# A change to a kernel

A Trainium2 kernel in Tile for eight cores. Each change is traced through the code before it is run; then its result is given, and at the end why.

## The inputs

From the reference program:

~~~python
D_MODEL = 1024
BATCH = 1
SEQ = 256
DEPTH = 1
DEC_BATCH = 1
DEC_SEQ = 512
PAST_LEN = 128
PLE_DIM = 256
N_ATTN_HEADS = 8
ATTN_HEAD_DIM = 64
ATTN_WIDTH = N_ATTN_HEADS * ATTN_HEAD_DIM
DILATED_PATTERNS = ((128, 1), (512, 4), (2048, 16))
REL_BUCKETS = 32
REL_MAX_DISTANCE = 1024
SSD_HEADS = 8
SSD_HEAD_DIM = 64
SSD_INNER = SSD_HEADS * SSD_HEAD_DIM
SSD_GROUPS = 2
SSD_STATE = 128
SSD_CONV = 5
SSD_CHUNK = 128
CONV_DIM = SSD_INNER + 2 * SSD_GROUPS * SSD_STATE
MIX_WIDTH = ATTN_WIDTH + SSD_INNER
IN_PROJ = 3 * ATTN_WIDTH + SSD_INNER + CONV_DIM + 2 * SSD_HEADS
PROJ_SPLITS = (ATTN_WIDTH, 2 * ATTN_WIDTH, 3 * ATTN_WIDTH, 3 * ATTN_WIDTH + SSD_INNER, 3 * ATTN_WIDTH + SSD_INNER + CONV_DIM)
N_EXPERTS = 16
EXPERT_FF = 2816
CAPACITY_FACTOR = 2
EPS = 1e-6
kernel_name = 'hybrid_dilated_ssd_expert_choice_encoder'
_drawn_inputs = setup_float32
def setup_float32(seed: int = 0) -> dict:
    key = jax.random.key(0)
    ks = jax.random.split(key, 24)
    f32 = jnp.float32
    nrm = lambda k, shape, scale: jax.random.normal(k, shape, f32) * scale
    gain = lambda k, shape: 1.0 + 0.05 * jax.random.normal(k, shape, f32)
    dt0 = jnp.exp(jax.random.uniform(ks[10], (DEPTH, 2, SSD_HEADS), f32, math.log(1e-3), math.log(1e-1)))
    return {
        'x_prompt': nrm(ks[0], (BATCH, SEQ, D_MODEL), 1.0),
        'x_sample': nrm(ks[1], (DEC_BATCH, DEC_SEQ, D_MODEL), 1.0),
        'p_prompt': nrm(ks[2], (DEPTH, BATCH, SEQ, PLE_DIM), 1.0),
        'p_sample': nrm(ks[3], (DEPTH, DEC_BATCH, DEC_SEQ, PLE_DIM), 1.0),
        'rel_bias': nrm(ks[4], (REL_BUCKETS, N_ATTN_HEADS), 0.2),
        'g_mix': gain(ks[5], (DEPTH, D_MODEL)),
        'w_in': nrm(ks[6], (DEPTH, D_MODEL, IN_PROJ), D_MODEL ** -0.5),
        'conv_w': nrm(ks[7], (DEPTH, SSD_CONV, CONV_DIM), SSD_CONV ** -0.5),
        'conv_b': nrm(ks[8], (DEPTH, CONV_DIM), 0.02),
        'dt_bias': dt0 + jnp.log(-jnp.expm1(-dt0)),
        'a_log': jnp.log(jax.random.uniform(ks[9], (DEPTH, 2, SSD_HEADS), f32, 1.0, 16.0)),
        'd_skip': gain(ks[11], (DEPTH, SSD_HEADS)),
        'g_ssd': gain(ks[12], (DEPTH, SSD_INNER)),
        'w_out': nrm(ks[13], (DEPTH, MIX_WIDTH, D_MODEL), MIX_WIDTH ** -0.5),
        'g_ffn': gain(ks[14], (DEPTH, D_MODEL)),
        'w_router': nrm(ks[15], (DEPTH, D_MODEL, N_EXPERTS), D_MODEL ** -0.5),
        'w_gate': nrm(ks[16], (DEPTH, N_EXPERTS, D_MODEL, EXPERT_FF), D_MODEL ** -0.5),
        'w_up': nrm(ks[17], (DEPTH, N_EXPERTS, D_MODEL, EXPERT_FF), D_MODEL ** -0.5),
        'w_down': nrm(ks[18], (DEPTH, N_EXPERTS, EXPERT_FF, D_MODEL), EXPERT_FF ** -0.5),
        'g_pg': gain(ks[19], (DEPTH, D_MODEL)),
        'w_pg': nrm(ks[20], (DEPTH, D_MODEL, D_MODEL), D_MODEL ** -0.5),
        'w_ple': nrm(ks[21], (DEPTH, PLE_DIM, D_MODEL), PLE_DIM ** -0.5),
        'g_ple': gain(ks[22], (DEPTH, D_MODEL)),
        'g_final': gain(ks[23], (D_MODEL,)),
    }
def setup_float32(seed=0):
    import zlib
    import numpy as np
    out = dict(_drawn_inputs(seed))
    spreads = {}
    factors = {'rel_bias': 3.078, 'd_skip': 2.88, 'g_pg': 7.25, 'g_ple': 2.845, 'conv_b': 3.048}
    for name, (base, spread) in spreads.items():
        noise = np.random.default_rng([zlib.crc32(name.encode()), seed]).standard_normal(out[name].shape)
        drawn = base * np.exp(spread * noise) if base else spread * noise
        out[name] = __import__('jax').numpy.asarray(drawn.astype(out[name].dtype))
    for name, factor in factors.items():
        out[name] = (out[name] * factor).astype(out[name].dtype)
    return out
def setup_inputs():
    return {k: jnp.asarray(v).astype(jnp.bfloat16) for k, v in setup_float32(0).items()}
~~~

## The kernel

This version passes the check below. Parts that the changes do not touch are left out, as marked.

~~~python
import math
from contextlib import ExitStack
import ml_dtypes
import numpy as np
import concourse.bass as bass
from concourse import mybir
from concourse.replica_groups import PhysicalAddress, get_dma_mask_from_physical, logical_to_physical_core_id
BF = mybir.dt.bfloat16
F32 = mybir.dt.float32
ALU = mybir.AluOpType
ACT = mybir.ActivationFunctionType
AX = mybir.AxisListType
ALL = ("core_a", "core_b", "hbm")
GROUPS = [list(range(8))]
EPS = 1e-6
NEG = -30000.0
BASE = 16384
SLOT = 4096
def input_shard_spec():
    return {
        "p_prompt": (None, None, ALL, None),
        "p_sample": (None, None, ALL, None),
        "rel_bias": (None, ALL),
        "dt_bias": (None, None, ALL),
        "a_log": (None, None, ALL),
        "d_skip": (None, ALL),
        "w_gate": (None, ALL, None, None),
        "w_up": (None, ALL, None, None),
        "w_down": (None, ALL, None, None),
    }
def _bucket(rel):
    n = np.abs(rel)
    large = 8 + (np.log(np.maximum(n, 1) / 8) / math.log(1024 / 8) * 8).astype(np.int32)
    large = np.minimum(large, 15)
    return (np.where(rel > 0, 16, 0) + np.where(n < 8, n, large)).astype(np.int32)
def _consts():
    p = np.arange(128)
    ident = np.eye(128)
    tie = np.where(p[None, :] < p[:, None], -2e-38, 0.0)
    blk = np.tile(np.arange(4)[None], (128, 1))
    tri_incl = (p[:, None] <= p[None, :]).astype(np.float64)
    iota = np.tile(np.arange(96)[None], (128, 1))
    cbf = np.concatenate([ident, ident[::-1], tri_incl, iota, blk, tie], 1)
    d = np.arange(1024) - 511
    cnt = (np.abs(d) <= 64).astype(int)
    cnt = cnt + ((d % 4 == 0) & (np.abs(d) <= 256)) + ((d % 16 == 0) & (np.abs(d) <= 1024))
    oh = np.zeros((33, 1024))
    oh[_bucket(d), np.arange(1024)] = 1.0
    oh[:, cnt == 0] = 0
    oh[32] = np.where(cnt > 0, np.log(np.maximum(cnt, 1)), NEG)
    return cbf.astype(ml_dtypes.bfloat16), oh.astype(ml_dtypes.bfloat16)
def kernel(tc, ins, outs):
    nc = tc.nc
    PE, V, S, G, SP = nc.tensor, nc.vector, nc.scalar, nc.gpsimd, nc.sync
    cbf_np, oh_np = _consts()
    cbf_d = nc.inline_tensor(cbf_np, name="cbf_d")
    oh_d = nc.inline_tensor(oh_np, name="oh_d")
    hank_d = nc.dram_tensor("hank_d", [1, 1024], BF)
    pid = SP.partition_id()
    vid = V.partition_id()
    grp = pid // 4
    w_in = ins["w_in"][0]
    wg_d, wu_d, wd_d = ins["w_gate"][0], ins["w_up"][0], ins["w_down"][0]
    with tc.sbuf_pool(name="arena", bufs=1) as ar, tc.psum_pool(name="ps", bufs=1) as pp, ExitStack() as regions:
        def after(i, j):
            tc.add_manual_dep(i.ins, j.ins.name, NOSYNC, reason="order")
        def region(*engines):
            regions.close()
            regions.enter_context(tc.manual_schedule(engines={mybir.EngineType.SP, mybir.EngineType.Pool, *engines}))
        ACTE, PEE, DVEE = mybir.EngineType.Activation, mybir.EngineType.PE, mybir.EngineType.DVE
        region()
        count = [0]
        def at(off, shape, dt, name):
            count[0] += 1
            assert off % 32 == 0
            return ar.tile(shape, dt, name=name, tag=f"{name}_{count[0]}", offset=off)
        class Region:
            def __init__(self, off, size):
                self.off, self.end = off, off + size
            def __call__(self, shape, dt, name):
                n = int(np.prod(shape[1:])) * (2 if dt == BF else 4)
                n = -(-n // 32) * 32
                o = self.off
                self.off += n
                assert self.off <= self.end, (name, self.off - self.end)
                return at(o, shape, dt, name)
        NOSYNC = mybir.DependencyInfo(mybir.DependencyClass.NoSync, mybir.DependencyReason.DATA)
        def slot(i):
            return BASE + i * SLOT
        def ps(tag, dt=F32):
            shape = [128, 8, 128] if dt == BF else [128, 512]
            return pp.tile(shape, dt, name=tag, tag=tag, bufs=1 if tag in ("ac", "tp") else 2)
        K = Region(0, BASE)
        cbf = K([128, 1380], BF, "cbf")
        cf = K([128, 512], F32, "cf")
        ones_ = K([128, 128], BF, "ones")
        ones = ones_[:]
        ident, jx, tri_ib = (cbf[:, i * 128:(i + 1) * 128] for i in range(3))
        iota, blkc, tie = cbf[:, 384:480], cbf[:, 480:484], cbf[:, 484:996]
        mf, mb = cbf[:, 996:1124], cbf[:, 1124:1252]
        identf, tri_i, tri_s, onesf = (cf[:, i * 128:(i + 1) * 128] for i in range(4))
        nones_ = K([128, 1], BF, "nones")
        nones = nones_[:]
        epsc = K([128, 1], F32, "epsc")[:, 0:1]
        x1 = K([96, 1024], F32, "x1")
        affo = K([96, 16], F32, "affo")
        xeT = K([128, 2, 8, 96], BF, "xeT")
        x1Tg = K([128, 8, 96], F32, "x1Tg")
        gcol = K([128, 4, 8], BF, "gcol")
        gff = K([128, 8], F32, "gff")
        gpf = K([128, 8], F32, "gpf")
        scf = K([64, 1], F32, "scf")
        rst = K([128, 8], F32, "rst")
        half = K([128, 1], F32, "half")
        rkr = K([96, 8, 2], F32, "rkr")
        last = []
        def wload(tile_ap, src):
            i = SP.dma_start(out=tile_ap, in_=src)
            if len(last) >= 4:
                tc.add_manual_dep(
                    i.ins, last[-4].ins.name,
                    mybir.DependencyInfo(mybir.DependencyClass.Sync, mybir.DependencyReason.DATA),
                    reason="short dma queue")
            last.append(i)
            return i
# ... lines 126 to 137 left out
        def issue(n):
            while n and order:
                key = order.pop(0)
                k, e, c = key
                if k == "p":
                    load_ple()
                    continue
                if k == "s":
                    load_small(c)
                    continue
                if k == "q":
                    load_wpg()
                    continue
                i = len(loaded)
                n -= 1
                o = first[i] if i < len(first) else cyc[(i - len(first)) % len(cyc)]
                if k == "d" and e == 1 and c >= 6:
                    t = [at(o, [128, 4, 256], BF, "wd"), at(o + 2048, [128, 4, 256], BF, "wd")]
                    f0, c0 = (c % 3) * 8, 512 + (c - 6) // 3 * 256
                    for f1 in (0, 4):
                        n1 = 4 if f1 == 0 or c % 3 < 2 else 2
                        f = f0 + f1
                        wload(t[f1 // 4][:, 0:n1, :],
                              wd_d[e, f * 128:(f + n1) * 128, c0:c0 + 256].rearrange("(k p) d -> p k d", p=128))
                elif k == "d":
                    t = at(o, [128, 4, 512], BF, "wd")
                    dh, f0 = c // 6, (c % 6) * 4
                    for j in range(2 if c % 6 < 5 else 1):
                        f = f0 + 2 * j
                        wload(t[:, 2 * j:2 * j + 2, :],
                              wd_d[e, f * 128:(f + 2) * 128, dh * 512:dh * 512 + 512].rearrange("(k p) d -> p k d", p=128))
                else:
                    src = wg_d if k == "g" else wu_d
                    t = at(o, [128, 8, 256], BF, "w" + k)
                    for h in range(2):
                        wload(t[:, h * 4:h * 4 + 4, :],
                              src[e, h * 512:(h + 1) * 512, c * 256:(c + 1) * 256].rearrange("(k p) f -> p k f", p=128))
                loaded[key] = t
# ... lines 176 to 178 left out
        RW = Region(slot(37), 3 * SLOT)
        wi = RW([128, 8, 578], BF, "wi")
        xn = RW([96, 1024], BF, "xn")
        wo = at(slot(43), [128, 8, 1024], BF, "wo")
        ohs = R0([33, 1024], BF, "ohs")
        hrow = R0([1, 1024], BF, "hrow")
        xTo = R0([128, 8, 96], BF, "xTo")
        rb = R0([33, 1], BF, "rb")
        grow = R0([32, 128], BF, "grow")
        cw = R0([6, 320], BF, "cw")
        hcol = R0([64, 8], BF, "hcol")
        hcf = R0([64, 8], F32, "hcf")
        scal = R0([128, 6], BF, "scal")
        wrb = R0([128, 8, 16], BF, "wrb")
        wdt = R0([128, 8, 16], BF, "wdt")
        wr = R0([128, 8, 16], F32, "wr")
        S.dma_start(out=wdt[:], in_=w_in[:, 3072:3088].rearrange("(k p) c -> p k c", p=128), allow_slow_non_contiguous=True)
        S.dma_start(out=wrb[:], in_=ins["w_router"][0].rearrange("(k p) e -> p k e", p=128))
        SP.dma_start(out=xown[0:32, :], in_=ins["x_prompt"][0][bass.ds(pid * 32, 32), :])
        SP.dma_start(out=xown[32:96, :], in_=ins["x_sample"][0][bass.ds(pid * 64, 64), :])
        G.dma_start(out=cbf[:, 0:612], in_=cbf_d[:, :])
        V.memset(cbf[:, 612:996], 0.0)
        V.memset(ones, 1.0)
        V.memset(nones, -1.0)
        V.memset(onesf, 1.0)
        V.tensor_copy(identf, ident)
        consts = [
            V.tensor_copy(tri_i, tri_ib),
            V.tensor_tensor(tri_s, tri_i, identf, ALU.subtract),
            V.tensor_scalar(mf, tri_i, 2e30, -1e30, ALU.mult, ALU.add),
            V.tensor_scalar(mb, tri_s, 2e30, -1e30, ALU.mult, ALU.add),
        ]
        V.memset(epsc, EPS)
        for i, n in enumerate(("g_mix", "g_pg", "g_ffn")):
            G.dma_start(out=grow[i * 8:i * 8 + 8, :], in_=ins[n][0].rearrange("(k p) -> k p", p=128))
        G.dma_start(out=grow[24:32, 0:64], in_=ins["g_ssd"][0].rearrange("(k p) -> k p", p=64))
        G.dma_start(out=ohs[:], in_=oh_d[:, :])
        V.memset(rb[:], 1.0)
        V.memset(half[:], -0.5)
        G.dma_start(out=rb[0:32, :], in_=ins["rel_bias"][:, :])
        def wiload(c0, src_off, n):
            i = SP.dma_start(out=wi[:, :, c0:c0 + n], in_=w_in[:, bass.ds(src_off, n)].rearrange("(k p) c -> p k c", p=128),
                             allow_slow_non_contiguous=True)
            last.append(i)
        wiload(512, pid * 64 + 1024, 64)
        wiload(384, pid * 64, 64)
        wiload(448, pid * 64 + 512, 64)
        wiload(256, pid * 64 + 2048, 64)
        wiload(320, pid * 64 + 1536, 64)
        SP.dma_start(out=scal[:, 0:2], in_=ins["dt_bias"][0].rearrange("d o -> o d").to_broadcast([128, 2]), allow_slow_non_contiguous=True)
        SP.dma_start(out=scal[:, 2:4], in_=ins["a_log"][0].rearrange("d o -> o d").to_broadcast([128, 2]), allow_slow_non_contiguous=True)
        SP.dma_start(out=scal[:, 4:5], in_=ins["d_skip"][:, :].to_broadcast([128, 1]), allow_slow_non_contiguous=True)
        for src, p0, p1 in ((ins["conv_w"][0], 0, 5), (ins["conv_b"], 5, 6)):
            SP.dma_start(out=cw[p0:p1, 0:256].rearrange("k (s c) -> k s c", s=2),
                         in_=src[:, 512:1024].rearrange("k (s c) -> k s c", s=2)[:, :, bass.ds(grp * 128, 128)])
            SP.dma_start(out=cw[p0:p1, 256:320], in_=src[:, bass.ds(pid * 64, 64)])
        wiload(0, grp * 128 + 2560, 128)
        wiload(128, grp * 128 + 2816, 128)
        issue(8)
        for (p0, r0) in ((64, 0), (0, 512)):
            for h in range(2):
                wload(wo[p0:p0 + 64, h * 4:h * 4 + 4, :],
                      ins["w_out"][0][r0 + h * 256:r0 + h * 256 + 256, :].rearrange("(r p) d -> p r d", p=64))
        issue(17)
        S.preload_act_table_set("natural_log_exp_and_others")
        junk = R0([128, 1024], BF, "junk")
        hoff = R0.off
        hank = R0([128, 896], BF, "hank")
        with tc.collective(replica_groups=GROUPS, shared_outs=[xT[:]], sems=1, stream="x") as cc:
            pt = ps("tp", BF)
            PE.transpose(pt[:, 0, 0:24], grow[0:24, :], ident[0:24, 0:24])
            V.tensor_copy(gcol[:, 0:3, :].rearrange("p i k -> p (i k)"), pt[:, 0, 0:24])
            S.activation(junk[0:96, 0:560], xown[:, 0:560], ACT.Square, accum_out=rst[0:96, 0:1])
            V.scalar_tensor_tensor(junk[0:96, 560:1024], xown[:, 560:1024], 1.0, xown[:, 560:1024], ALU.mult, ALU.mult,
                                   accum_out=rst[0:96, 2:3])
            V.tensor_tensor(rst[0:96, 0:1], rst[0:96, 0:1], rst[0:96, 2:3], ALU.add)
            S.activation(rst[0:96, 1:2], rst[0:96, 0:1], ACT.Ln, bias=epsc[0:96], scale=1.0 / 1024)
            S.activation(rst[0:96, 1:2], rst[0:96, 1:2], ACT.Exp, scale=-0.5)
            V.tensor_scalar(xn[:], xown[:], rst[0:96, 1:2], None, ALU.mult)
            for h in range(2):
                pt = ps(("tp", "ac")[h], BF)
                s = slice(h * 4, h * 4 + 4)
                for k in range(4):
                    c = (h * 4 + k) * 128
                    last_t = PE.transpose(pt[:, k, 0:96], xn[:, c:c + 128], ident[0:96, 0:96])
                last_x = V.tensor_tensor(xTo[:, s, :], pt[:, 0:4, 0:96], gcol[:, 0, s].unsqueeze(2).to_broadcast([128, 4, 96]), ALU.mult)
            for i in consts:
                after(i, last_x)
            for h in range(2):
                p_ = ps("pj")
                after(PE.matmul(p_[0:1, :], rb[:], ohs[:, h * 512:(h + 1) * 512], start=True, stop=True), last_t)
                S.copy(hrow[:, h * 512:(h + 1) * 512], p_[0:1, :])
            inc = cc.remote_dma_broadcast_einops(xT[:].rearrange("p r k f -> p r (k f)"), xTo[:].rearrange("p k f -> p (k f)"),
                                                 remote_sem=cc.sems[0], repeat="R p f -> S p R f")
            G.dma_start(out=hank_d[:, :], in_=hrow[:])
            hap = hank_d[:, :]
            G.dma_start(out=hank[:], in_=bass.AP(tensor=hap.tensor, offset=hap.offset, ap=[[1, 128], [1, 896]]))
            xoff = R0.off
            xbp = R0([128, 3, 776], BF, "xbp")
            for c0, c1 in ((0, 2), (258, 262), (774, 776)):
                V.memset(xbp[:, :, c0:c1], 0.0)
            cc.wait_inc(cc.sems[0], inc, acquire=[xT[:]])
        for d in range(2):
            after(V.tensor_copy(wi[:, :, 576 + d:577 + d], wdt[:, :, bass.ds(vid + d * 8, 1)]), last_x)
        ptw = ps("tp", BF)
        PE.transpose(ptw[:, 3, 0:32], grow[:], ident[0:32, 0:32])
        V.tensor_copy(hcol[:], ptw[0:64, 3, 24:32])
        cwT = R0([128, 3, 6], F32, "cwT")
        for m, (c0, n) in enumerate(((0, 128), (128, 128), (256, 64))):
            PE.transpose(ptw[0:n, m, 0:6], cw[:, c0:c0 + n], ident[0:6, 0:6])
        V.tensor_copy(cwT[:, 0:2, :], ptw[:, 0:2, 0:6])
        V.tensor_copy(cwT[0:64, 2, :], ptw[0:64, 2, 0:6])
        dg = R0([128, 3, 5, 128], BF, "dg")
        for m in range(3):
            n = 128 if m < 2 else 64
            for k in range(5):
                V.tensor_scalar(dg[0:n, m, k, 0:n], ident[0:n, 0:n], cwT[0:n, m, k:k + 1], None, ALU.mult)
        A = R0([128, 2], F32, "A")
        S.activation(A[:], scal[:, 2:4], ACT.Exp)
        seqs = ((0, 256, 0), (256, 512, 260))
        zoff = R0.off
# ... lines 300 to 309 left out
        def xcols(si, k):
            return xT[:, :, k, 0:32] if si == 0 else xT[:, :, k, 32:96]
        def proj(c0, si):
            n = seqs[si][1]
            p_ = ps("pj")
            for k in range(8):
                PE.matmul(p_[:, 0:n], wi[:, k, c0:c0 + 128], xcols(si, k), start=k == 0, stop=k == 7)
            return p_
        voff = R0.off
        vdf = R0([66, 768], F32, "vdf")
        for si in (1, 0):
            q0, n, b0 = seqs[si]
            p_ = ps("pj")
            for k in range(8):
                PE.matmul(p_[0:66, 0:n], wi[:, k, 512:578], xcols(si, k), start=k == 0, stop=k == 7)
            (S.copy if si else V.tensor_copy)(vdf[:, q0:q0 + n], p_[0:66, 0:n])
        pv = ps("ac")
        for t in range(6):
            PE.transpose(pv[:, t * 66:t * 66 + 66], vdf[:, t * 128:(t + 1) * 128], identf[0:66, 0:66])
# ... lines 329 to 337 left out
        for d in range(2):
            V.tensor_scalar(dtc[:, d, :], dtc[:, d, :], scal[:, d:d + 1], None, ALU.add)
        dtf = dtc[:].rearrange("p d t -> p (d t)")
        V.scalar_tensor_tensor(d2[:], dtf, -1.0, dtf, ALU.mult, ALU.min)
        S.activation(d2[:], d2[:], ACT.Exp)
        S.activation(d2[:], d2[:], ACT.Ln, bias=onesf[:, 0:1])
        V.scalar_tensor_tensor(dtf, dtf, 0.0, d2[:], ALU.max, ALU.add)
        V.tensor_scalar(d2[:], dtf, 1e-35, None, ALU.max)
        S.activation(lnd[:].rearrange("p d t -> p (d t)"), d2[:], ACT.Ln)
        for d in range(2):
# ... lines 348 to 350 left out
        V.tensor_copy(pre[:, :, 3:4], av[:, :, 2:3])
        V.tensor_tensor(pre[:, :, 4:5], av[:, :, 2:3], av[:, :, 3:4], ALU.add)
        V.tensor_tensor(pre[:, :, 5:6], pre[:, :, 4:5], av[:, :, 4:5], ALU.add)
        for si in (1, 0):
            q0, n, b0 = seqs[si]
            p_ = proj(384, si)
            V.tensor_scalar(qT[:, q0:q0 + n], p_[0:64, 0:n], 0.125, None, ALU.mult)
            S.copy(kT[:, q0:q0 + n], p_[64:128, 0:n])
        pc = ps("ac")
        for d in range(2):
            PE.matmul(pc[:, d * 6:d * 6 + 6], (tri_i, tri_s)[d], av[:, d, :], start=True, stop=False)
            PE.matmul(pc[:, d * 6:d * 6 + 6], onesf, pre[:, d, :], start=False, stop=True)
        V.tensor_copy(cum[:].rearrange("p d t -> p (d t)"), pc[:, 0:12])
        V.tensor_tensor(bia[:, 0, :], lnd[:, 0, :], cum[:, 0, :], ALU.subtract)
        V.tensor_tensor(bia[:, 1, :], lnd[:, 1, :], cum[:, 1, :], ALU.add)
        RS = R0.off
        W = R0([128, 6, 512], BF, "W")
        Df = R0([128, 2, 6, 128], F32, "Df")
        Wd = at(voff, [128, 2, 6, 128], BF, "Wd")
        E_ = [at(slot(25) + 2048 + i * 1024, [128, 512], BF, "E") for i in range(2)]
        ET_ = [at(slot(25) + 4096 + i * 1024, [128, 4, 128], BF, "ET") for i in range(2)]
        nm = R0([128, 6, 2], F32, "nm")
        def attn_a(T):
# ... lines 374 to 381 left out
            E = E_[T % 2]
# ... lines 383 to 386 left out
        def attn_b(T):
# ... lines 388 to 392 left out
                po[si] = ps("ac")
            E, ET = E_[T % 2], ET_[T % 2]
# ... lines 395 to 403 left out
        def rows(si):
# ... lines 405 to 408 left out
                pr = ps("rw")
# ... lines 410 to 412 left out
            for t in range(nt):
                T = t0 + t
# ... lines 415 to 418 left out
            for t in range(nt):
                T = t0 + t
# ... lines 421 to 424 left out
        def proj_conv(m, si):
            q0, n, b0 = seqs[si]
            p_ = proj(m * 128, si)
            dst = xbp[:, m, b0 + 2:b0 + 2 + n]
            if m == 0:
                V.tensor_copy(dst, p_[:, 0:n])
            elif m == 1:
                S.copy(dst, p_[:, 0:n])
            else:
                V.tensor_copy(dst[0:64], p_[0:64, 0:n])
                S.copy(zr[:, q0:q0 + n], p_[64:128, 0:n])
# ... lines 436 to 457 left out
        for t in range(6):
            b = (t if t < 2 else t - 2) * 128
            V.tensor_tensor(W[:, t, b:b + 128], Wd[:, 0, t, :], Wd[:, 1, t, :], ALU.add)
        issue(3)
        def warm(n, behind):
            p_ = ps("rw")
            for i in range(n):
                j = PE.matmul(p_[:], ident, cbf[:, 0:512], start=True, stop=True)
                after(j, behind)
        RC = Region(slot(40), 3 * SLOT)
        BT = RC([128, 768], BF, "BT")
        CT = RC([128, 768], BF, "CT")
# ... lines 470 to 484 left out
        V.tensor_copy(gff[:], gcol[:, 2, :])
        V.tensor_scalar(gpf[:], gcol[:, 1, :], 16.0, None, ALU.mult)
        V.tensor_copy(scf[:], scal[0:64, 4:5])
        V.tensor_scalar(dsk[:], ident[0:64, 0:64], scf[:], None, ALU.mult)
        V.tensor_tensor(wr[:], wrb[:], gcol[:, 2, :].unsqueeze(2).to_broadcast([128, 8, 16]), ALU.mult)
        with tc.collective(replica_groups=GROUPS, shared_outs=[mixa[:]], sems=2, stream="mix") as cc:
            inc1 = cc.remote_dma_broadcast_einops(mixa[64:128], mixs[64:128], remote_sem=cc.sems[1], rearrange="R p S f -> S p R f")
            for si in (1, 0):
# ... lines 493 to 495 left out
                def cb(t):
                    pcb[t] = ps("at")
                    PE.matmul(pcb[t][:, 0:n], BT[:, (t0 + t) * 128:(t0 + t + 1) * 128], CT[:, q0:q0 + n], start=True, stop=True)
                cb(0)
                cb(1)
                px = ps("tp", BF)
                for t in range(nt):
                    PE.transpose(px[:, t, 0:64], xsT[:, (t0 + t) * 128:(t0 + t + 1) * 128], ident[0:64, 0:64])
                silus.append(S.copy(xtok[:, t0:t0 + nt, :], px[:, 0:nt, 0:64]))
                py = ps("ac")
                for t in range(nt):
                    T = t0 + t
                    Gt = Gt_[t % 2]
                    V.tensor_tensor(Gt[:, 0:n], pcb[t][:, 0:n], W[:, T, 0:n], ALU.mult)
                    PE.matmul(py[0:64, 0:n], xtok[:, T, :], Gt[:, 0:n], start=t == 0, stop=False)
                    if t + 2 < nt:
                        cb(t + 2)
                ssd = PE.matmul(py[0:64, 0:n], dsk[:], xsT[:, q0:q0 + n], start=False, stop=True)
                o = mixs[0:64, :, 0:32] if si == 0 else mixs[0:64, :, 32:96]
                mixed = V.tensor_tensor(o, py[0:64, 0:n].rearrange("p (c f) -> p c f", c=8),
                                zs[:, q0:q0 + n].rearrange("p (c f) -> p c f", c=8), ALU.mult)
            for r in range(8):
                if r < 6:
                    i = V.tensor_scalar(wo[0:64, r, :], wo[0:64, r, :], hcf[:, r:r + 1], None, ALU.mult)
                    tc.add_manual_dep(i.ins, mixed.ins.name, NOSYNC, reason="later")
                else:
                    i = S.activation(wo[0:64, r, :], wo[0:64, r, :], ACT.Copy, scale=hcf[:, r:r + 1])
                    tc.add_manual_dep(i.ins, silus[-1].ins.name, NOSYNC, reason="later")
            inc0 = cc.remote_dma_broadcast_einops(mixa[0:64], mixs[0:64], remote_sem=cc.sems[0], rearrange="R p S f -> S p R f")
            cc.wait_inc(cc.sems[1], inc1, acquire=[mixa[64:128]])
            cc.wait_inc(cc.sems[0], inc0, acquire=[mixa[0:64]])
        issue(3)
        region(ACTE)
        RM = Region(RS, slot(37) - RS)
        hna = RM([128, 6, 1024], BF, "hna")
        affr = RM([128, 6, 2], F32, "affr")
        hn = RM([96, 1024], BF, "hn")
        sq = at(zoff, [64, 8, 96], BF, "sq")
# ... lines 534 to 537 left out
        RG = Region(slot(25) + 2048, RS - slot(25) - 2048)
# ... lines 539 to 542 left out
        LT = Region(toff, RS - toff)
        hT = [LT([128, 22, 96], BF, "hT")]
        sg_ = [LT([128, 192], BF, "sg") for _ in range(3)]
        last_gu = {}
        def gate_up(e, c):
            wgt, wut = loaded["g", e, c], loaded["u", e, c]
            p_ = ps("pj")
            for u, w in ((0, wgt), (1, wut)):
                for f in range(2):
                    for k in range(8):
                        oo = (u * 2 + f) * 96
                        last_gu[e] = PE.matmul(p_[:, oo:oo + 96], w[:, k, f * 128:(f + 1) * 128], xeT[:, e, k, :],
                                               start=k == 0, stop=k == 7)
            sg = sg_[c % 3]
            S.activation(sg[:], p_[:, 0:192], ACT.Silu)
            V.tensor_tensor(hT[e][:, 2 * c:2 * c + 2, :].rearrange("p f t -> p (f t)"), sg[:], p_[:, 192:384], ALU.mult)
            issue(2)
        with tc.collective(replica_groups=GROUPS, shared_outs=[hna[:], affr[:], rkr[:]], sems=3, stream="route") as cc:
            pre = S.preload_act_table_set("natural_log_exp_and_others")
            for one in silus:
                tc.add_manual_dep(pre.ins, one.ins.name, NOSYNC, reason="table order")
# ... lines 564 to 566 left out
            for g in range(2):
                for r in range(4):
                    pgm = PE.matmul(pg[0:64, g * 96:g * 96 + 96], ones[0:64, 0:64], sq[:, g * 4 + r, :], start=r == 0, stop=r == 3)
            S.activation(rbg[:], pg[0:64, 0:192], ACT.Ln, bias=epsc[0:64], scale=1.0 / 256)
            S.activation(rbg[:], rbg[:], ACT.Exp, scale=-0.5)
            for g in range(2):
                s = slice(g * 4, g * 4 + 4)
                V.tensor_tensor(mixa[0:64, s, :], mixa[0:64, s, :],
                                rbg[:, g * 96:g * 96 + 96].unsqueeze(1).to_broadcast([64, 4, 96]), ALU.mult)
            warm(8, pgm)
            px1 = [ps("pj"), ps("pj")]
            def x1t(h):
                pt = ps("at")
                for k in range(4):
                    c = (h * 4 + k) * 128
                    PE.transpose(pt[:, k * 96:k * 96 + 96], x1[:, c:c + 128], identf[0:96, 0:96])
                (V.tensor_copy if h else S.copy)(x1T[:, h * 4:h * 4 + 4, :].rearrange("p k t -> p (k t)"), pt[:, 0:384])
            for h in range(2):
                for r in range(8):
                    PE.matmul(px1[h][0:96, :], mixa[:, r, :], wo[:, r, h * 512:(h + 1) * 512], start=r == 0, stop=r == 7)
                V.tensor_tensor(x1[:, h * 512:(h + 1) * 512], px1[h][0:96, :], xown[:, h * 512:(h + 1) * 512], ALU.add)
                S.activation(junk[0:96, 0:512], x1[:, h * 512:(h + 1) * 512], ACT.Square, accum_out=rst[0:96, 2 + h:3 + h])
                x1t(h)
            V.tensor_tensor(rst[0:96, 4:5], rst[0:96, 2:3], rst[0:96, 3:4], ALU.add)
            S.activation(rst[0:96, 5:6], rst[0:96, 4:5], ACT.Ln, bias=epsc[0:96], scale=1.0 / 1024)
            S.activation(rst[0:96, 5:6], rst[0:96, 5:6], ACT.Exp, scale=-0.5)
            issue(6)
            rs1 = rst[0:96, 5:6]
            hnv = V.tensor_scalar(hn[:, 0:512], x1[:, 0:512], rs1, None, ALU.mult)
            S.activation(hn[:, 512:1024], x1[:, 512:1024], ACT.Copy, scale=rs1)
            pl = ps("ac")
# ... lines 598 to 632 left out
                pcs = ps("ac")
# ... lines 634 to 663 left out
            for c in range(2):
                gate_up(0, c)
            dispatch(1)
            for (b0, nb, cap, off) in ((0, 2, 32, 0.0), (2, 4, 64, 32.0)):
                for e in range(2):
                    sl = slice(b0, b0 + nb)
                    V.tensor_scalar(rks[:, sl, e], rnk[:, e, sl], float(cap), 1000.0, ALU.is_ge, ALU.mult)
                    V.scalar_tensor_tensor(rks[:, sl, e], rnk[:, e, sl], off, rks[:, sl, e], ALU.add, ALU.add)
            i2 = cc.remote_dma_broadcast_einops(rkr[:], rks[:], remote_sem=cc.sems[2], rearrange="R (S a) b e -> S (b a) R e",
                                                sizes=dict(a=16, b=6))
            cc.wait_inc(cc.sems[2], i2, acquire=[rkr[:]])
        region()
        def load_small(i):
            out, src = ((pin[0:32, :], ins["p_prompt"][0, 0]), (pin[32:96, :], ins["p_sample"][0, 0]),
                        (g2[:, 0, :], ins["g_ple"][:, :]), (g2[:, 1, :], ins["g_final"][:].unsqueeze(0)))[i]
            SP.dma_start(out=out, in_=src)
        def load_ple():
            for h in range(2):
                wload(wple[:, h, :], ins["w_ple"][0][h * 128:h * 128 + 128, :])
        def load_wpg():
            wload(wpg[:, 0, :], ins["w_pg"][0][0:128, :])
        L = Region(slot(25), 12 * SLOT)
        hT.append(L([128, 22, 96], BF, "hT"))
# ... lines 687 to 712 left out
        fin = at(slot(43), [96, 8, 1024], BF, "fin")
        yT = [L([128, 4, 96], BF, "yT") for _ in range(2)]
        def ws_a(e, dh, p_):
            for c in range(6):
                w = loaded["d", e, dh * 6 + c]
                for j in range(4 if c < 5 else 2):
                    f = c * 4 + j
                    for m in range(4):
                        i = PE.matmul(p_[:, m * 96:m * 96 + 96], w[:, j, m * 128:m * 128 + 128], hT[e][:, f, :],
                                      start=f == 0 and m == 0, stop=f == 21 and m == 3, skip_group_check=True)
                        if f == 0 and m == 0:
                            after(i, last_gu[e])
                issue(1)
        def ws_q(c, p_):
            w = loaded["d", 1, 6 + c]
            for j in range(8 if c < 2 else 6):
                f = c * 8 + j
                for m in range(2):
                    PE.matmul(p_[:, m * 96:m * 96 + 96], w[j // 4][:, j % 4, m * 128:m * 128 + 128], hT[1][:, f, :],
                              start=f == 0 and m == 0, stop=f == 21 and m == 1, skip_group_check=True)
        def ws_b(e, c0, n, p_, y, tp=None):
            pt = tp or ps("tp", BF)
            for m in range(n):
                PE.transpose(pt[0:96, m, :], y[:, m, :], ident)
            V.tensor_copy(ye[e][:, c0:c0 + n * 128], pt[0:96, 0:n, :].rearrange("p m t -> p (m t)"))
        def evac(p_, n, y):
            S.copy(y[:, 0:n, :].rearrange("p m t -> p (m t)"), p_[:, 0:n * 96])
        def down_ws(e, dh):
            p_ = ps("rw")
            ws_a(e, dh, p_)
            evac(p_, 4, yT[dh])
            ws_b(e, dh * 512, 4, p_, yT[dh])
        copies = []
        def down_q(p_, c):
            w = loaded["d", 1, 9 + c]
            for j in range(8 if c < 2 else 6):
                f = c * 8 + j
                PE.matmul(p_[0:96, 256:512], hT[1][:, f, :], w[j // 4][:, j % 4, :], start=f == 0, stop=f == 21)
            if c == 2:
                copies.append(S.copy(ye[1][:, 768:1024], p_[0:96, 256:512]))
        def selection(e):
            for r in range(8):
                V.tensor_scalar(swt[:, :, r, :], iota[0:96, :].rearrange("p (b a) -> p b a", b=6), rkr[:, r, e:e + 1],
                                affo[:, 2 * r + e:2 * r + e + 1], ALU.is_equal, ALU.mult)
            pt = ps("tp", BF)
            for b in range(6):
                PE.transpose(pt[:, b, 0:96], swt[:, b].rearrange("p r a -> p (r a)"), ident[0:96, 0:96])
            V.tensor_copy(sel[:, e], pt[:, 0:6, 0:96])
        def rs_from(dst, a, b):
            if b is not None:
                V.tensor_tensor(dst, a, b, ALU.add)
            G.tensor_tensor(dst, dst, half[0:96], ALU.pow)
        def add_eps(a):
            V.tensor_scalar(a, a, 1024 * EPS, None, ALU.add)
        def ple():
            pt = ps("tp", BF)
            for k in range(2):
                PE.transpose(pt[:, k, 0:96], pin[:, k * 128:(k + 1) * 128], ident[0:96, 0:96])
            V.tensor_copy(pinT[:], pt[:, 0:2, 0:96])
            for h in range(2):
# ... lines 773 to 777 left out
            for i, gb in enumerate((gpb, gnb)):
                for h in range(2):
                    p_ = ps("at")
                    PE.matmul(p_[0:96, :], ones[0:1, 0:96], g2[:, i, h * 512:h * 512 + 512], start=True, stop=True)
                    S.activation(gb[:, h * 512:h * 512 + 512], p_[0:96, :], ACT.Copy, scale=(16.0, 32.0)[i])
            add_eps(st[:, 0:1])
            rs_from(st[:, 2:3], st[:, 0:1], st[:, 1:2])
            V.scalar_tensor_tensor(ehb[:], eh[:], st[:, 2:3], gpb[:], ALU.mult, ALU.mult)
        for c in range(2, 11):
            gate_up(0, c)
            if c == 4:
                selection(0)
            if c == 7:
                selection(1)
        with tc.collective(replica_groups=GROUPS, shared_outs=[yea[0][:], *(y[:] for y in yea1)], sems=4, stream="ye") as cc:
            pat = dict(sizes=dict(a=16, b=6), repeat="R (b a) f -> S (R a) b f")
            down_ws(0, 0)
            down_ws(0, 1)
            j0 = cc.remote_dma_broadcast_einops(yea[0][:], ye[0][:], remote_sem=cc.sems[0], **pat)
            cc.wait_inc(cc.sems[0], j0, acquire=[yea[0][:]])
            for c in range(11):
                gate_up(1, c)
                if c == 4:
                    for r in range(8):
                        V.memset(fin[:, r, :], 0.0)
                if c == 8:
                    ple()
            region(ACTE, DVEE, PEE)
            cmt = [ps("at"), ps("at")]
            pgt = [ps("pj"), ps("pj")]
            def com(e, k0, k1):
                for k in range(k0, k1):
                    if e == 0:
                        y, c = yea[0], k * 128
                    elif k < 4:
                        y, c = yea1[0], k * 128
                    else:
                        y, c = yea1[1 + (k - 4) // 2], k % 2 * 128
                    for b in range(6):
                        PE.matmul(cmt[k // 4][:, k % 4 * 96:k % 4 * 96 + 96], y[:, b, c:c + 128], sel[:, e, b, :],
                                  start=e == 0 and k % 4 == 0 and b == 0, stop=e == 1 and k % 4 == 3 and b == 5,
                                  skip_group_check=True)
            def x2_cols(k0, k1):
                n = k1 - k0
                s, c = slice(k0, k1), slice(k0 % 4 * 96, (k0 % 4 + n) * 96)
                V.tensor_tensor(x2c[:, s, :], cmt[k0 // 4][:, c].rearrange("p (k t) -> p k t", k=n), x1Tg[:, s, :], ALU.add)
                V.tensor_tensor(x2T[:, s, :], x2c[:, s, :], gpf[:, s].unsqueeze(2).to_broadcast([128, n, 96]), ALU.mult)
                S.activation(sqc[:, s, :], x2c[:, s, :], ACT.Square)
            def stat(k0, k1):
                for k in range(k0, k1):
                    PE.matmul(pst[0:96, 0:1], sqc[:, k, :], ones[:, 0:1], start=k == 0, stop=k == 7)
            def tokens(k0, k1):
                h = k0 // 4
                if k0 % 4 == 0:
                    PE.matmul(pcm[h][0:96, :], ident[0:96, 0:96], ehb[:, h * 512:h * 512 + 512], start=True, stop=False,
                              skip_group_check=True)
                for k in range(k0, k1):
                    PE.matmul(pcm[h][0:96, k % 4 * 128:k % 4 * 128 + 128], x2c[:, k, :], identf, is_transpose=True,
                              start=False, stop=False, skip_group_check=True)
            def gate(k, h2):
                PE.matmul(pgt[h2][0:96, :], x2T[:, k, :], wpg[:, k, h2 * 512:h2 * 512 + 512], start=k == 0, stop=k == 1)
            def gates(*ks):
                for k in ks:
                    gate(k, 0)
                    gate(k, 1)
            p1, pq = ps("rw"), ps("rw")
            ws_a(1, 0, p1)
            evac(p1, 4, yT[0])
            ws_q(0, pq)
            ws_b(1, 0, 4, p1, yT[0])
            j1 = cc.remote_dma_broadcast_einops(yea1[0][:], ye[1][:, 0:512], remote_sem=cc.sems[1], **pat)
            cc.wait_inc(cc.sems[1], j1, acquire=[yea1[0][:]])
# ... lines 850 to 852 left out
            ws_q(2, pq)
            evac(pq, 2, yT[1])
            pst = p1
            for k in range(2, 6):
                wload(wpg[:, k, :], ins["w_pg"][0][k * 128:(k + 1) * 128, :])
            tq = ps("tp", BF)
            pcm = [ps("ac")]
            com(1, 0, 4)
            x2_cols(0, 4)
            down_q(pq, 0)
            ws_b(1, 512, 2, pq, yT[1], tq)
            pcm.append(ps("tp"))
            jq0 = cc.remote_dma_broadcast_einops(yea1[1][:], ye[1][:, 512:768], remote_sem=cc.sems[2], **pat)
# ... lines 866 to 872 left out
            for k in (6, 7, 1):
                i = SP.dma_start(out=wpg[:, k, :], in_=ins["w_pg"][0][k * 128:(k + 1) * 128, :])
                tc.add_manual_dep(
                    i.ins, copies[-1].ins.name,
# ... lines 877 to 918 left out
        SP.dma_start(out=outs[0][0, 0:32, :], in_=ob[0:32])
        SP.dma_start(out=outs[1][0, 0:64, :], in_=ob[32:96])
# ... lines 921 to 924 left out
~~~

## The check

Each version is built for the chip and then run in the instruction-level simulator with its race detector on. The run must end, and the outputs must be finite and agree with the reference within bounds. A version can fail by a data race, a semaphore race, a deadlock, NaN or inf, wrong values, a read of memory that it has not written, or a refusal by the build. The simulator fills memory that was never written with NaN and refuses most reads of bytes that still belong to an earlier tile. Tile gives a tile its slot at its first write; tiles of one tag take their slots in the order in which the code first writes them, while other ready work may be reordered; a deadlock over slots is found when the kernel is built.

## Change 1, to the kernel above

~~~diff
--- before.py
+++ after.py
@@ -36,11 +36,8 @@
 def _consts():
     p = np.arange(128)
     ident = np.eye(128)
-    tie = np.where(p[None, :] < p[:, None], -2e-38, 0.0)
-    blk = np.tile(np.arange(4)[None], (128, 1))
     tri_incl = (p[:, None] <= p[None, :]).astype(np.float64)
-    iota = np.tile(np.arange(96)[None], (128, 1))
-    cbf = np.concatenate([ident, ident[::-1], tri_incl, iota, blk, tie], 1)
+    cbf = np.concatenate([ident, ident[::-1], tri_incl], 1)
     d = np.arange(1024) - 511
     cnt = (np.abs(d) <= 64).astype(int)
     cnt = cnt + ((d % 4 == 0) & (np.abs(d) <= 256)) + ((d % 16 == 0) & (np.abs(d) <= 1024))
@@ -96,7 +93,7 @@
         ones_ = K([128, 128], BF, "ones")
         ones = ones_[:]
         ident, jx, tri_ib = (cbf[:, i * 128:(i + 1) * 128] for i in range(3))
-        iota, blkc, tie = cbf[:, 384:480], cbf[:, 480:484], cbf[:, 484:996]
+        iota, blkc, tie = cbf[:, 384:480], cbf[:, 384:388], cbf[:, 484:996]
         mf, mb = cbf[:, 996:1124], cbf[:, 1124:1252]
         identf, tri_i, tri_s, onesf = (cf[:, i * 128:(i + 1) * 128] for i in range(4))
         nones_ = K([128, 1], BF, "nones")
@@ -193,10 +190,14 @@
         wdt = R0([128, 8, 16], BF, "wdt")
         wr = R0([128, 8, 16], F32, "wr")
         S.dma_start(out=wdt[:], in_=w_in[:, 3072:3088].rearrange("(k p) c -> p k c", p=128), allow_slow_non_contiguous=True)
+        S.dma_start(out=scal[:, 0:2], in_=ins["dt_bias"][0].rearrange("d o -> o d").to_broadcast([128, 2]), allow_slow_non_contiguous=True)
+        S.dma_start(out=scal[:, 2:4], in_=ins["a_log"][0].rearrange("d o -> o d").to_broadcast([128, 2]), allow_slow_non_contiguous=True)
+        S.dma_start(out=scal[:, 4:5], in_=ins["d_skip"][:, :].to_broadcast([128, 1]), allow_slow_non_contiguous=True)
         S.dma_start(out=wrb[:], in_=ins["w_router"][0].rearrange("(k p) e -> p k e", p=128))
         SP.dma_start(out=xown[0:32, :], in_=ins["x_prompt"][0][bass.ds(pid * 32, 32), :])
         SP.dma_start(out=xown[32:96, :], in_=ins["x_sample"][0][bass.ds(pid * 64, 64), :])
-        G.dma_start(out=cbf[:, 0:612], in_=cbf_d[:, :])
+        G.dma_start(out=cbf[:, 0:384], in_=cbf_d[:, :])
+        V.memset(cbf[:, 480:484], 0.0)
         V.memset(cbf[:, 612:996], 0.0)
         V.memset(ones, 1.0)
         V.memset(nones, -1.0)
@@ -207,6 +208,7 @@
             V.tensor_tensor(tri_s, tri_i, identf, ALU.subtract),
             V.tensor_scalar(mf, tri_i, 2e30, -1e30, ALU.mult, ALU.add),
             V.tensor_scalar(mb, tri_s, 2e30, -1e30, ALU.mult, ALU.add),
+            V.tensor_scalar(tie[:, 0:128], tri_i, 2e-38, -2e-38, ALU.mult, ALU.add),
         ]
         V.memset(epsc, EPS)
         for i, n in enumerate(("g_mix", "g_pg", "g_ffn")):
@@ -216,8 +218,9 @@
         V.memset(rb[:], 1.0)
         V.memset(half[:], -0.5)
         G.dma_start(out=rb[0:32, :], in_=ins["rel_bias"][:, :])
-        def wiload(c0, src_off, n):
-            i = SP.dma_start(out=wi[:, :, c0:c0 + n], in_=w_in[:, bass.ds(src_off, n)].rearrange("(k p) c -> p k c", p=128),
+        def wiload(c0, src_off, n, k0=0, k1=8):
+            i = SP.dma_start(out=wi[:, k0:k1, c0:c0 + n],
+                             in_=w_in[k0 * 128:k1 * 128, bass.ds(src_off, n)].rearrange("(k p) c -> p k c", p=128),
                              allow_slow_non_contiguous=True)
             last.append(i)
         wiload(512, pid * 64 + 1024, 64)
@@ -225,14 +228,12 @@
         wiload(448, pid * 64 + 512, 64)
         wiload(256, pid * 64 + 2048, 64)
         wiload(320, pid * 64 + 1536, 64)
-        SP.dma_start(out=scal[:, 0:2], in_=ins["dt_bias"][0].rearrange("d o -> o d").to_broadcast([128, 2]), allow_slow_non_contiguous=True)
-        SP.dma_start(out=scal[:, 2:4], in_=ins["a_log"][0].rearrange("d o -> o d").to_broadcast([128, 2]), allow_slow_non_contiguous=True)
-        SP.dma_start(out=scal[:, 4:5], in_=ins["d_skip"][:, :].to_broadcast([128, 1]), allow_slow_non_contiguous=True)
+        wiload(0, grp * 128 + 2560, 128, 0, 4)
         for src, p0, p1 in ((ins["conv_w"][0], 0, 5), (ins["conv_b"], 5, 6)):
             SP.dma_start(out=cw[p0:p1, 0:256].rearrange("k (s c) -> k s c", s=2),
                          in_=src[:, 512:1024].rearrange("k (s c) -> k s c", s=2)[:, :, bass.ds(grp * 128, 128)])
             SP.dma_start(out=cw[p0:p1, 256:320], in_=src[:, bass.ds(pid * 64, 64)])
-        wiload(0, grp * 128 + 2560, 128)
+        wiload(0, grp * 128 + 2560, 128, 4, 8)
         wiload(128, grp * 128 + 2816, 128)
         issue(8)
         for (p0, r0) in ((64, 0), (0, 512)):
@@ -280,6 +281,9 @@
             cc.wait_inc(cc.sems[0], inc, acquire=[xT[:]])
         for d in range(2):
             after(V.tensor_copy(wi[:, :, 576 + d:577 + d], wdt[:, :, bass.ds(vid + d * 8, 1)]), last_x)
+        p_ = ps("ac")
+        PE.matmul(p_[:, 0:96], ones, tri_ib[:, 0:96], start=True, stop=True)
+        after(V.tensor_scalar(iota, p_[:, 0:96], -1.0, None, ALU.add), last_x)
         ptw = ps("tp", BF)
         PE.transpose(ptw[:, 3, 0:32], grow[:], ident[0:32, 0:32])
         V.tensor_copy(hcol[:], ptw[0:64, 3, 24:32])
@@ -515,7 +519,7 @@
                 mixed = V.tensor_tensor(o, py[0:64, 0:n].rearrange("p (c f) -> p c f", c=8),
                                 zs[:, q0:q0 + n].rearrange("p (c f) -> p c f", c=8), ALU.mult)
             for r in range(8):
-                if r < 6:
+                if r < 5:
                     i = V.tensor_scalar(wo[0:64, r, :], wo[0:64, r, :], hcf[:, r:r + 1], None, ALU.mult)
                     tc.add_manual_dep(i.ins, mixed.ins.name, NOSYNC, reason="later")
                 else:
@@ -737,11 +741,6 @@
             V.tensor_copy(ye[e][:, c0:c0 + n * 128], pt[0:96, 0:n, :].rearrange("p m t -> p (m t)"))
         def evac(p_, n, y):
             S.copy(y[:, 0:n, :].rearrange("p m t -> p (m t)"), p_[:, 0:n * 96])
-        def down_ws(e, dh):
-            p_ = ps("rw")
-            ws_a(e, dh, p_)
-            evac(p_, 4, yT[dh])
-            ws_b(e, dh * 512, 4, p_, yT[dh])
         copies = []
         def down_q(p_, c):
             w = loaded["d", 1, 9 + c]
@@ -791,11 +790,17 @@
                 selection(1)
         with tc.collective(replica_groups=GROUPS, shared_outs=[yea[0][:], *(y[:] for y in yea1)], sems=4, stream="ye") as cc:
             pat = dict(sizes=dict(a=16, b=6), repeat="R (b a) f -> S (R a) b f")
-            down_ws(0, 0)
-            down_ws(0, 1)
+            p0, p1 = ps("rw"), ps("rw")
+            ws_a(0, 0, p0)
+            evac(p0, 4, yT[0])
+            ws_a(0, 1, p1)
+            ws_b(0, 0, 4, p0, yT[0])
+            evac(p1, 4, yT[1])
+            gate_up(1, 0)
+            ws_b(0, 512, 4, p1, yT[1])
             j0 = cc.remote_dma_broadcast_einops(yea[0][:], ye[0][:], remote_sem=cc.sems[0], **pat)
             cc.wait_inc(cc.sems[0], j0, acquire=[yea[0][:]])
-            for c in range(11):
+            for c in range(1, 11):
                 gate_up(1, c)
                 if c == 4:
                     for r in range(8):
~~~

### Trace

1. Hunks in order.
 - `_consts`: `tie`, `blk`, `iota` are dropped; `cbf_d` shrinks from 612 to 384 columns.
 - `blkc` becomes `cbf[:, 384:388]`.
 - Three `scal` loads move from the SP queue to the Activation queue.
 - The `cbf` DMA fills columns 0:384; a memset covers 480:484.
 - `tie[:, 0:128]` is built on Vector and joins `consts`.
 - `wiload` gains `k0, k1`; the load of columns 0:128 is split in two.
 - A matmul into an "ac" tile builds `iota`.
 - `wo` row 5 goes from Vector to Scalar.
 - `down_ws` is removed and unrolled, with `gate_up(1, 0)` placed before the second `ws_b`.

2. Are all of `cbf[:, 0:996]` still written? The DMA writes 0:384, the `iota` write 384:480, the memset 480:484, the `tie` write 484:612, and the old memset 612:996. `mf` and `mb` fill 996:1252 as before. The widest printed read is `cbf[:, 0:512]` in `warm`; each of its columns has a writer traced earlier. The memset of 480:484 is what closes that read, because `blkc` no longer names those columns. The DMA sizes agree at 384 on both sides.

3. Does `tie` keep its values? The old array had -2e-38 where column < p, else 0. `tri_incl[p, j]` is 1 where p <= j. The new op gives 1·2e-38 − 2e-38 = 0 there, an exact cancellation of one fp32 number, and −2e-38 where j < p. That magnitude is above the smallest normal number (about 1.18e-38), so the bf16 store is an ordinary rounding, the same as the host's cast. Columns 128:512 of `tie` were 0 and stay 0 through `cbf[:, 612:996]`. The input `tri_i` is fp32 in SBUF, written by the first entry of `consts`; Tile orders that read after its write.

4. `consts` are held by `after(i, last_x)`. Could this make a cycle with `tie`? `last_x` needs `xTo`'s inputs: a PSUM transpose and `gcol`. Neither reads `tie` nor `tri_i`; `ident` comes from the DMA. The edge runs one way, so no cycle forms.

5. Does the matmul produce the iota? It computes `ones.T @ tri_ib[:, 0:96]`: every output row at column j is the count of p <= j, j + 1. Column 0 gives 1, column 47 gives 48, column 95 gives 96; minus 1 these are 0, 47, 95, on all 128 partitions. All are below 256 and exact in bf16. `blkc` is columns 0..3 of it: 0, 1, 2, 3, the old `blk`. Operands are bf16 in SBUF and the output is 96 fp32 columns of one bank; Vector reads PSUM and writes SBUF, which it may do.

6. Who reads `iota` or `blkc` before that write? The first printed read is `selection`, much later. `rank` and `dispatch` are partly left out, but they belong to the routing collective, traced after this point. The tile dependency on `cbf` orders those reads behind the write.

7. Does the extra "ac" tile, with `bufs=1`, jam the slot? First writes run in code order: the h=1 transpose tile, the new `p_`, then `pv`. The first is released by `last_x`. The new one is written by a matmul that needs only `ones` and `tri_ib`, and read by a Vector op placed after `last_x` on the same engine. `pv` then waits for that read. The new matmul waits for `last_x`, and `last_x` does not wait for it; nothing needed by its reader waits for `pv`. `start=True` clears the bank's stale bits, so the sum is overwritten, as the PSUM page of the Trainium skill describes. No deadlock arises.

8. `scal` on the Activation queue: `scal = R0([128, 6], BF, "scal")` precedes the new lines. Columns 0:2, 2:4, 4:5 are filled with the same access patterns. Readers (`A`, the `dtc` additions, `scf`) get a DMA completion wait from Tile whichever queue issues. These are plain copies without cast, so HWDGE is legal.

9. `wiload` split: first trip `wi[:, 0:4, 0:128]` from rows 0:512, second `wi[:, 4:8, 0:128]` from rows 512:1024. Shapes are [128, 4, 128] on both sides, and together they cover the old region. `last` now holds 8 entries instead of 7 before `issue(8)`, so the first `wload` waits on `last[-4]`, entry 4, the 320-column load, already issued earlier on SP. It only throttles; no forward wait appears.

10. `wo` row 5: `S.activation(wo[0:64, 5, :], ..., ACT.Copy, scale=hcf[:, 5:6])` is the form rows 6 and 7 use. The scale is a [64, 1] fp32 pointer on the same partitions as the data. Product and rounding match. Copy is in every table set. Its edge to `silus[-1]` points back in the trace. The `px1` matmuls read `wo[:, r, :]` after it by data dependency.

11. The unrolled down projection, "rw" with `bufs=2`. `ws_a(0, 0, p0)` takes the first slot, `ws_a(0, 1, p1)` the second, in that order. `evac` frees `p0` and later `p1`; the rebound `p1, pq` come after both. `ws_b` ignores its `p_` except as a name and takes "tp" with one slot: the first copy to `ye[0][:, 0:512]` frees it, then the second covers 512:1024. `evac` of `yT[0]` precedes its `ws_b`, and likewise for `yT[1]`; both halves of `ye[0]` are written before `j0` is traced.

12. Does `gate_up(1, 0)` find its weights? `issue` calls run 6 in the first `ws_a`, 6 in the second, then 2 at the end of `gate_up(1, 0)`: the same sequence as formerly, since `ws_b` and `evac` issue nothing. So `loaded["g", 1, 0]` and `loaded["u", 1, 0]` exist and every slot of `cyc` is taken in the same order. `hT.append(L(...))` precedes it, so `hT[1]` exists; `xeT[:, 1]` comes from `dispatch(1)`, traced in the route collective.

13. Does pulling that step before `j0` overwrite live data? It writes `hT[1]` columns 0:2, `sg_[0]` and a "pj" tile. `yT` and `hT[1]` come from the same bump region `L`, hence disjoint. `hT[0]` is last read by `ws_a(0, 1)`, still before. `gate_up(1, 0)` needs nothing from `yea[0]`. The exact slots in `first` and `cyc` are in left-out lines; the printed lines show no clash with `ye[0]`.

14. Loop remainder: `range(1, 11)` runs c = 1..10, so c = 4 and c = 8 still fire, and c = 0 is done once. The semaphore for `j0` and its `wait_inc` are unchanged. No printed call of `down_ws` remains.

15. No fault was found. The riskiest new access is the read of `blkc`/`iota` now produced on chip, closed by `V.tensor_scalar(iota, p_[:, 0:96], -1.0, ...)` traced before every printed reader with the old values. Next comes the early `gate_up(1, 0)`, closed by the unchanged `issue` sequence. The forecast is that the version passes.

Verdict before the run: it passes the check (chance of passing: 87 in 100).

### Result

The version passed the check.

## Why change 1 passed

A near version read memory that it had not written, or went out of bounds:

~~~text
concourse.bass_interp.WorkerFailure: Worker process crashed during simulation: 1 (exit code 1), 2 (exit code 1), 3 (exit code 1), 4 (exit code 1), 5 (exit code 1), 6 (exit code 1), 7 (exit code 1), 8 (exit code 1)
Worker 1 raised RuntimeError: Attempt to read data for sbuf tensor cbf_106 (id: 6) accessed memory that's partially uninitialized
(The other workers' errors are in this exception's `raised`, and on stderr.)
~~~

From that version to this one:

~~~diff
--- before.py
+++ after.py
@@ -198,4 +198,5 @@
         SP.dma_start(out=xown[32:96, :], in_=ins["x_sample"][0][bass.ds(pid * 64, 64), :])
         G.dma_start(out=cbf[:, 0:384], in_=cbf_d[:, :])
+        V.memset(cbf[:, 480:484], 0.0)
         V.memset(cbf[:, 612:996], 0.0)
         V.memset(ones, 1.0)
~~~

The easiest place to break was the coverage of `cbf`. The old `G.dma_start(out=cbf[:, 0:612], in_=cbf_d[:, :])` filled `iota`, `blkc` and the start of `tie` in one transfer; the new one stops at column 384. Columns 384:480 now come from the `V.tensor_scalar(iota, ...)` write, 484:612 from the `tie[:, 0:128]` write, and 612:996 from the older memset. With `blkc` moved to `cbf[:, 384:388]`, nothing names 480:484 any more, yet `warm` streams `cbf[:, 0:512]` through the PE as its moving operand.

`V.memset(cbf[:, 480:484], 0.0)` closes that gap of four columns. The near version differs only by lacking this line, and its run stopped with "Attempt to read data for sbuf tensor cbf_106 (id: 6) accessed memory that's partially uninitialized". "Partially" fits a 512-column read with four unwritten columns; the message does not name the reader, and `warm` is the only printed read that takes in those four columns. The values are harmless to the result, since no printed line reads the product of `warm`. The deciding rule comes from the check and the message: a read of unwritten bytes by an ordinary matmul is refused even when its result is discarded.

On a chip. No chip run of this version is shown, and a pass in the simulator leaves that open.

The trace in hindsight. Step 2 decided it: it listed the writers of columns 0:996 and tied the memset of 480:484 to the read in `warm`, which is the very line the near version lacks. Step 9 holds: counted from zero, `last[-4]` of the eight printed entries is entry 4, the load to column 320. Step 6 is false where it calls `selection` the first printed read of `iota` or `blkc`: `warm(8, pgm)` in the routing collective streams `cbf[:, 0:512]`, which includes columns 384:480, before `selection` is called. That read is also traced after the `iota` write, so the forecast is not affected. Steps 6 and 13 leaned on left-out lines: the code for the ranks and the body of `dispatch`, and the slots in `first` and `cyc`. The pass settles both for the simulator.

To carry over. When a constant load is narrowed and its columns are rebuilt or renamed piece by piece, add up the written column ranges against the widest read of the whole tile, including dummy reads such as a warm-up matmul whose product is never used.
